# A change to a kernel

A Trainium2 kernel in raw Bass. Each change is traced through the code before it is run; then its result is given, and at the end why.

## The inputs

From the reference program:

~~~python
D_MODEL = 1024
BATCH = 1
SEQ = 256
DEPTH = 2
N_MIXERS = 2
EPS = 1e-6
A_HEADS = 16
A_KV_HEADS = 4
A_HEAD_DIM = D_MODEL // A_HEADS
A_GROUP = A_HEADS // A_KV_HEADS
A_QKV_DIM = (A_HEADS + 2 * A_KV_HEADS) * A_HEAD_DIM
WINDOW = 128
ROPE_THETA = 10000.0
B_HEADS = 8
B_HEAD_DIM = D_MODEL // B_HEADS
B_KEY_DIM = B_HEADS * B_HEAD_DIM
B_IN_DIM = 4 * B_KEY_DIM + 2 * B_HEADS
CONV_WIDTH = 4
CHUNK = 64
D_FF = 3584
N_EXPERTS = 8
TOP_K = 2
kernel_name = "hybrid_swa_sink_gdn_moe"
_drawn_inputs = setup_inputs
def setup_inputs(seed: int = 0) -> dict:
    key = jax.random.key(seed)
    ks = iter(jax.random.split(key, 32))
    n_a = (DEPTH + 1) // 2
    n_b = DEPTH // 2
    def normal(shape, scale):
        return jax.random.normal(next(ks), shape, jnp.float32) * scale
    def gain(shape):
        return 1.0 + 0.02 * jax.random.normal(next(ks), shape, jnp.float32)
    x = jax.random.normal(next(ks), (BATCH, SEQ, D_MODEL), jnp.float32)
    dt = jnp.exp(jax.random.uniform(next(ks), (n_b, B_HEADS), jnp.float32, math.log(1e-3), math.log(1e-1)))
    dt_bias = dt + jnp.log(-jnp.expm1(-dt))
    a_log = jnp.log(jax.random.uniform(next(ks), (n_b, B_HEADS), jnp.float32, 1.0, 16.0))
    return {
        'x': x,
        'a_norm': gain((n_a, D_MODEL)),
        'a_w_qkv': normal((n_a, D_MODEL, A_QKV_DIM), D_MODEL ** -0.5),
        'a_b_qkv': normal((n_a, A_QKV_DIM), 0.02),
        'a_sinks': normal((n_a, A_HEADS), 1.0),
        'a_w_o': normal((n_a, A_HEADS * A_HEAD_DIM, D_MODEL), (A_HEADS * A_HEAD_DIM) ** -0.5),
        'f_norm': gain((n_a, D_MODEL)),
        'f_w_gate': normal((n_a, D_MODEL, D_FF), D_MODEL ** -0.5),
        'f_w_up': normal((n_a, D_MODEL, D_FF), D_MODEL ** -0.5),
        'f_w_down': normal((n_a, D_FF, D_MODEL), D_FF ** -0.5),
        'b_norm': gain((n_b, D_MODEL)),
        'b_w_in': normal((n_b, D_MODEL, B_IN_DIM), D_MODEL ** -0.5),
        'b_conv_w': normal((n_b, CONV_WIDTH, 3 * B_KEY_DIM), CONV_WIDTH ** -0.5),
        'b_a_log': a_log,
        'b_dt_bias': dt_bias,
        'b_o_norm': gain((n_b, B_HEAD_DIM)),
        'b_w_o': normal((n_b, B_KEY_DIM, D_MODEL), B_KEY_DIM ** -0.5),
        'm_norm': gain((n_b, D_MODEL)),
        'm_w_router': normal((n_b, D_MODEL, N_EXPERTS), D_MODEL ** -0.5),
        'm_w_gate': normal((n_b, N_EXPERTS, D_MODEL, D_FF), D_MODEL ** -0.5),
        'm_w_up': normal((n_b, N_EXPERTS, D_MODEL, D_FF), D_MODEL ** -0.5),
        'm_w_down': normal((n_b, N_EXPERTS, D_FF, D_MODEL), D_FF ** -0.5),
        'final_norm': gain((D_MODEL,)),
    }
def setup_inputs(seed=0):
    import zlib
    import numpy as np
    out = dict(_drawn_inputs(seed))
    spreads = {}
    factors = {}
    for name, (base, spread) in spreads.items():
        noise = np.random.default_rng([zlib.crc32(name.encode()), seed]).standard_normal(out[name].shape)
        drawn = base * np.exp(spread * noise) if base else spread * noise
        out[name] = __import__('jax').numpy.asarray(drawn.astype(out[name].dtype))
    for name, factor in factors.items():
        out[name] = (out[name] * factor).astype(out[name].dtype)
    return out
~~~

## The kernel

This version passes the check below. Parts that the changes do not touch are left out, as marked.

~~~python
import concourse.bass as bass
from concourse import mybir
from contextlib import ExitStack
import numpy as np
D = 1024
T = 256
TT = T // 128
KD = D // 128
F = 3584
CH = 512
NC = F // CH
E = 8
# ... lines 13 to 22 left out
RAW = 6
SPLIT = 3
SUB = 2048
# ... lines 26 to 35 left out
def per_partition_columns(a_norm, f_norm, b_norm, m_norm, conv_w, w_in, w_router):
    gains = [np.asarray(g, np.float32)[0].reshape(KD, 128).T for g in (a_norm, f_norm, b_norm, m_norm)]
    taps = np.asarray(conv_w, np.float32)[0].reshape(TAPS * 24, 128).T
    wide = np.concatenate([np.asarray(w_in, np.float32)[0][:, 4096:4112], np.asarray(w_router, np.float32)[0]], 1)
# ... lines 40 to 63 left out
def hybrid_kernel(nc, x, a_w_qkv, a_b_qkv, a_sinks, a_w_o, f_w_gate, f_w_up, f_w_down,
# ... lines 65 to 74 left out
    with ExitStack() as ctx:
# ... lines 76 to 78 left out
        def sem(name):
            if name not in sems:
                sems[name] = ctx.enter_context(nc.semaphore(name))
            return sems[name]
        sb("pad_weights", [128, 224])
        WH = sb("w_high", [128, SPLIT, SUB], f32r)
        WL = sb("w_low", [128, SPLIT, SUB], f32r)
        W = sb("w_raw", [128, RAW, SUB])
# ... lines 87 to 98 left out
        cols = col_w[:, 0:128]
# ... lines 100 to 126 left out
        with ExitStack() as c:
            cv = sb("cv", [128, 24, T], c=c)
            with ExitStack() as c2:
                WL4 = sb("w_o_low", [128, SUB], f32r, c=c2)
# ... lines 131 to 138 left out
            with ExitStack() as c2:
                WH4 = sb("w_o_high", [128, SUB], f32r, c=c2)
# ... lines 141 to 145 left out
            (ba_b, ba_a, t_a, t_b, beta, gate, gcum, egc, kdec, egn, sso, rso) = (
                sb(n, HS, c=c) for n in ("ba_b", "ba_a", "t_a", "t_b", "beta", "gate", "gcum", "egc",
                                         "kdec", "egn", "sso", "rso"))
# ... lines 149 to 200 left out
        GDN_COLS = (2, 3, 0, 1, 4, 5, 6, 7)
        def halves(s):
            return slice(HALF * s, HALF * s + HALF)
# ... lines 204 to 211 left out
        w_in = [sem(f"w_in{i}") for i in range(RAW)]
        hi_done, lo_done = sem("hi_done"), sem("lo_done")
# ... lines 214 to 234 left out
        def raw_view(slot, kind):
            if kind == "cols":
                return W[:, slot, :].rearrange("p (k c) -> p k c", k=4)
            return W[:, slot, :].rearrange("p (f c) -> p f c", f=2)
        def fetch(sp, n, r, kind, src):
# ... lines 240 to 245 stand in the diff
                act.wait_ge(w_used, n - SPLIT + 1 + r * RAW)
            nc.scalar.activation(WH[:, n % SPLIT, :], W[:, n % RAW, :], ACT.Copy).then_inc(hi_done, 1)
        def split_low(dve, n, r=0):
            dve.wait_ge(hi_done, n + 1 + r * RAW)
            nc.vector.tensor_tensor(WL[:, n % SPLIT, :], W[:, n % RAW, :], WH[:, n % SPLIT, :].bitcast(f32),
                                    ALU.subtract).then_inc(lo_done, 1)
        def high_low(n, blocks):
            w = "p (k c) -> p k c"
            return (WH[:, n % SPLIT, :].rearrange(w, k=blocks), WL[:, n % SPLIT, :].rearrange(w, k=blocks))
# ... lines 255 to 258 left out
        def col_src(w, cb, half):
            return w.rearrange("(k p) c -> p k c", p=128)[:, 4 * half:4 * half + 4, cb * CH:(cb + 1) * CH]
        block = ctx.enter_context(nc.Block())
        @block.sync
        def _(sp):
            def fetch_cols(n, w, blocks):
                for cb in range(blocks):
                    for half in range(2):
                        fetch(sp, n, 0, "cols", col_src(w, cb, half))
                        n += 1
            def ffn_stream(n0, r0, gate, up, down, loop_r):
# ... lines 270 to 276 left out
                for i, (w, half) in enumerate(((g, 0), (g, 1), (u, 0), (u, 1))):
                    fetch(sp, n0 + i, r0, "cols", block_of(w, half, 0))
                with sp.Fori(0, NC - 1) as i:
                    r = loop_r(i)
                    for k, (w, half) in enumerate(((g, 0), (g, 1), (u, 0), (u, 1))):
                        fetch(sp, n0 + 4 + k, r, "cols", block_of(w, half, i + 1))
                    for half in range(2):
                        fetch(sp, n0 + 8 + half, r, "rows", d[:, ds(4 * i + 2 * half, 2), :])
                for half in range(2):
                    fetch(sp, n0 + SUBS_FFN - 2 + half, r0, "rows", d[:, 4 * (NC - 1) + 2 * half:4 * (NC - 1) + 2 * half + 2, :])
            x_v = x[0].rearrange("(t p) d -> p t d", p=128)
            for t in range(TT):
                sp.dma_start(h[:, t], x_v[:, t]).then_inc(sem(f"x_in{t}"), 16)
            sp.dma_start(cst[:, 0:128], consts[:, 0:128]).then_inc(sem("ident_in"), 16)
# ... lines 291 to 296 stand in the diff
                for half in range(2):
                    for cb in range(2):
                        fetch(sp, base["att"] + 6 + 2 * half + cb, 0, "cols", col_src(a_w_o[0], cb, half))
            if "ffn" in stages:
                ffn_stream(base["ffn"], 0, f_w_gate, f_w_up, f_w_down, lambda i: i)
            if "gdn" in stages:
                for c, cb in enumerate(GDN_COLS):
                    for half in range(2):
                        fetch(sp, base["gdn"] + 2 * c + half, 0, "cols", col_src(b_w_in[0], cb, half))
                fetch_cols(base["gdn"] + 16, b_w_o[0], D // CH)
            if "moe" in stages:
                n0 = base["moe"]
                def fetch_block(n, r, m):
                    if n >= RAW:
                        sp.wait_ge(lo_done, n - RAW + 1 + r * RAW)
                    sp.dma_start(W[:, n % RAW, :], m_w_blocks[m] if isinstance(m, int) else m_w_blocks[ds(m, 1)].rearrange("a p c -> p (a c)"))\
                        .then_inc(w_in[n % RAW], 16)
                def job(j, e):
                    for k in range(4):
                        fetch_block(n0 + k, j * NC, e * SUBS_FFN + k)
                    with sp.Fori(0, NC - 1) as i:
# ... lines 318 to 323 left out
                with sp.Fori(0, E * NC - 1) as q:
# ... lines 325 to 328 left out
                sp.wait_ge(sem("jobs_done"), 1)
                njobs = sp.value_load(jobs[0:1, NJ:NJ + 1], min_val=E, max_val=JOBS)
                with sp.Fori(E, JOBS) as j:
                    with sp.If(j < njobs):
                        e = sp.value_load(jobs[0:1, ds(j + 1, 1)], min_val=0, max_val=E - 1)
                        job(j, e)
            out_v = out[0].rearrange("(t p) d -> p t d", p=128)
            for t in range(TT):
                sp.wait_ge(sem("fin_done"), t + 1)
                sp.dma_start(out_v[:, t], fin[:, t]).then_inc(sem("stored"), 16)
            sp.wait_ge(sem("stored"), 16 * TT)
        @block.gpsimd
        def _(pool):
# ... lines 342 to 347 left out
            def norm(name):
                n = norm_no[name]
                for t in range(TT):
                    s = slice(t, t + 1)
# ... lines 352 to 360 left out
            def list_jobs():
# ... lines 362 to 369 left out
                link(G.tensor_tensor(offs[:], opos[:], iota8, ALU.subtract))
# ... lines 371 to 421 left out
            def deltanet_pool():
# ... lines 423 to 427 left out
                for t in range(TT):
                    G.tensor_tensor(E_[:, t], over_heads(C("mask_t"), BH), per_head(gcum[:, t], 128), ALU.subtract)\
# ... lines 430 to 463 left out
                for l in range(2, LEVELS):
# ... lines 465 to 472 left out
                    if l == 4:
                        G.tensor_tensor(k_tok[:, 0], k_tok[:, 0], per_head(kdec[:, 0], BD), ALU.mult).then_inc(sem("kd_done"), 1)
# ... lines 475 to 484 left out
            for st in ("att", "ffn", "gdn", "moe"):
                if st not in stages:
                    continue
                norm(st)
                if st == "att":
                    pool.wait_ge(w_in[1], 16)
                    pool.dma_start(bias[:], a_b_qkv[0].partition_broadcast(128)).then_inc(loaded_att, 16)
                    pool.dma_start(sinks[:], a_sinks[0].partition_broadcast(128)).then_inc(loaded_att, 16)
                    pool.wait_ge(lo_done, base["att"] + 4)
# ... lines 494 to 498 left out
                if st != "gdn":
                    continue
# ... lines 501 to 503 left out
        def _(act):
# ... lines 505 to 512 left out
            def small_high():
                act.wait_ge(sem("cols_in"), 16)
                nc.scalar.activation(sw[:, :, 0], small_w, ACT.Copy).then_inc(sem("swH_done"), 1)
# ... lines 516 to 523 left out
            def turn(name, scaled):
# ... lines 525 to 527 left out
                for b in range(4):
                    act.wait_ge(xt_ps, 4 * m + b + 1)
                    for kk in range(2):
                        k = 2 * b + kk
                        scale = cols[:, 8 * NORM_COL[name] + k:8 * NORM_COL[name] + k + 1] if scaled else 1.0
                        last = nc.scalar.activation(xH[:, k, :], PS[:, 4 + b, 256 * kk:256 * kk + 256], ACT.Copy, scale=scale)
# ... lines 534 to 538 left out
            def turn_tile(name, t):
                b0, m = TILE_BANK[name, t], TILE_NO[name, t]
                for b in range(2):
                    act.wait_ge(sem("tile_ps"), 2 * m + b + 1)
                    nc.scalar.activation(xH[:, 4 * b:4 * b + 4, 128 * t:128 * t + 128],
                                         PS[:, b0 + b, :].rearrange("p (k c) -> p k c", k=4), ACT.Copy).then_inc(sem("tile_high"), 1)
            def attention(n0):
                f0 = base["ffn"]
                def evict_qk(i, t, bank):
                    act.wait_ge(sem("qkT_ps"), 2 * i + t + 1)
                    b = (8, 0, 4)[i]
                    nc.scalar.activation(qkT[:, b:b + 4, 128 * t:128 * t + 128], PS[:, bank, :].rearrange("p (b c) -> p b c", b=4),
                                         ACT.Copy, scale=1.0 if i == 0 else AD ** -0.5).then_inc(sem("qkT_done"), 1)
                def exps(a):
# ... lines 553 to 556 left out
                    for hh in range(AG):
                        last = nc.scalar.activation(prob[:, a % 2, hh, 0:nk], PS[:, 2 + 2 * (a % 2) + hh % 2, hh // 2 * nk:hh // 2 * nk + nk],
                                                    ACT.Exp, bias=negm[:, a, hh:hh + 1])
                    last.then_inc(sem("exp_done"), 1)
                def sink_exp(a):
                    act.wait_ge(sem("sink_in"), a + 1)
                    nc.scalar.activation(sink_e[:, a], sink_e[:, a], ACT.Exp).then_inc(sem("sink_exp"), 1)
                def probs_out(a):
# ... lines 565 to 567 left out
                        act.wait_ge(sem("pv_ps"), a - 1)
                    nc.scalar.activation(probT[:, a % 2, 0:AG * (t + 1), :],
                                         PS[:, 6:7 + t, :].rearrange("p b (n q) -> p (b n) q", q=128), ACT.Copy)\
                        .then_inc(sem("probT_done"), 1)
                def o_high(half, t):
                    act.wait_ge(sem("tile_ps"), 2 * half + t + 1)
# ... lines 574 to 580 stand in the diff
                small_high()
                act.wait_ge(sem("ident_in"), 16)
                nc.scalar.activation(eyeR[:], ident, ACT.Copy)
                act.wait_ge(sem("cst_in"), 16)
                nc.scalar.activation(maskR[:], over_heads(C("att"), 2), ACT.Copy).then_inc(sem("mask_in"), 1)
                for n in range(3, 6):
                    split_high(act, n0 + n)
                evict_qk(0, 0, 4)
                evict_qk(0, 1, 5)
                split_high(act, n0 + 6)
# ... lines 591 to 633 left out
            def ffn(n0):
# ... lines 635 to 638 left out
                def turned(c):
                    for t in range(TT):
                        act.wait_ge(sem("f_turn_ps"), 2 * c + t + 1)
                        nc.scalar.activation(faH[:, t], PS[:, 6 + t, :].rearrange("p (f q) -> p f q", f=4), ACT.Copy)\
# ... lines 643 to 656 left out
            def deltanet(n0):
# ... lines 658 to 668 left out
                def first_tap(c):
                    act.wait_ge(w_used, n0 + 2 * c + 2)
                    cb = GDN_COLS[c]
                    for f in range(4):
                        w = 32 + 24 * (TAPS - 1) + 4 * cb + f
                        last = nc.scalar.activation(cv[:, 4 * cb + f, :], PS[:, 2 * (c % 2) + f // 2, T * (f % 2):T * (f % 2) + T],
                                                    ACT.Copy, scale=cols[:, w:w + 1])
                    last.then_inc(sem("tap0_done"), 1)
                def silu(c):
                    act.wait_ge(sem("taps_done"), c + 1)
                    cb = GDN_COLS[c]
                    nc.scalar.activation(cv[:, 4 * cb:4 * cb + 4, :], cv[:, 4 * cb:4 * cb + 4, :], ACT.Silu)\
# ... lines 681 to 690 left out
                def turned_back(j):
                    dst = (kT, qT)[j // 2][:, 4 * (j % 2):4 * (j % 2) + 4, :]
                    act.wait_ge(sem("tT_ps"), j + 1)
                    nc.scalar.activation(dst, PS[:, A:A + 2, :].rearrange("p b (n q) -> p (b n) q", q=T), ACT.Copy)\
                        .then_inc(sem("tT_done"), 1)
                def decay_exp(t):
                    act.wait_ge(sem("decay_in"), t + 1)
                    nc.scalar.activation(E_[:, t], E_[:, t], ACT.Exp).then_inc(sem("decay_done"), 1)
# ... lines 699 to 702 left out
                act.wait_ge(sem("gate_in"), 1)
                link(nc.scalar.activation(t_a[:], t_a[:], ACT.Exp))
                nc.scalar.activation(t_a[:], t_a[:], ACT.Ln, bias=1.0)
                nc.scalar.activation(beta[:], ba_b[:], ACT.Exp, scale=-1.0)
                nc.scalar.activation(nega[:], hpar[:, 0], ACT.Exp).then_inc(sem("gate_exp"), 1)
# ... lines 708 to 714 stand in the diff
                squares(0)
                split_high(act, n0 + 7)
                silu(1)
# ... lines 718 to 724 stand in the diff
                silu(2)
                split_high(act, n0 + 10)
                first_tap(3)
                decay_exp(1)
                squares(2)
# ... lines 730 to 741 left out
                def v_evict(c):
# ... lines 743 to 745 left out
                    nc.scalar.activation(v_tok[:, :, h0:h0 + 4, :], PS[:, b:b + 2, :].rearrange("p t (n d) -> p t n d", d=BD), ACT.Copy)\
# ... lines 747 to 757 left out
                def left(l, t):
                    n = 2 * (l - 1) + t
                    act.wait_ge(sem("yn_ps"), n + 1)
                    nc.scalar.activation(Y[0:HALF, t], half_bank((CC, B)[t], 0), ACT.Copy).then_inc(sem("y_left"), 1)
                def new_x(l, t):
# ... lines 763 to 765 left out
                        act.wait_ge(sem("xf_zero"), 1)
                    for s in range(2):
                        dst = X[halves(s), t] if l < LEVELS - 1 else XF[halves(s), t, :, halves(s)]
                        last = nc.scalar.activation(dst, half_bank(A, s), ACT.Copy)
                    last.then_inc(sem("x_done"), 1)
                for l in range(1, LEVELS):
# ... lines 772 to 782 stand in the diff
                for t in range(TT):
                    act.wait_ge(sem("x12_ps"), t + 1)
                    nc.scalar.activation(XF[0:HALF, t, :, HALF:128], PS[0:HALF, (CC, B)[t] + 1, :].rearrange("p (n q) -> p n q", q=HALF),
                                         ACT.Copy).then_inc(sem("x12_done"), 1)
                for k, (dst, b) in enumerate(((x0_s, Z), (s1_s, A), (x1_s, A))):
                    act.wait_ge(sem("scan_ps"), 2 * k + 1)
                    nc.scalar.activation(dst[:, 0:4, :], pair(b)[:, 0:4, :], ACT.Copy).then_inc(sem("scan_left"), 1)
                    if k == 0:
                        act.wait_ge(w_in[(n0 + 19) % RAW], 16 * ((n0 + 19) // RAW + 1))
                        nc.scalar.activation(WH4[:], W[:, (n0 + 19) % RAW, :], ACT.Copy).then_inc(hi_done, 1)
# ... lines 793 to 803 left out
            def experts(n0):
                act.dma_start(w_fin[:], bcast(final_norm)).then_inc(sem("w_fin_in"), 16)
                def rows_high(t):
                    act.wait_ge(xs_done, TT * norm_no["moe"] + t + 1)
                    nc.scalar.activation(xsH[:, t], xs[:, t], ACT.Copy).then_inc(sem("xsH_done"), 1)
                def all_gate_high(t):
# ... lines 810 to 813 left out
                    nc.scalar.activation(ysH[:, CH * t:CH * t + CH], PS[:, 2 + t, :], ACT.Copy).then_inc(sem("all_gate_high"), 1)
# ... lines 815 to 826 left out
                for b in range(2):
                    act.wait_ge(sem("gathered_ps"), b + 1)
                    nc.scalar.activation(xH[:, 4 * b:4 * b + 4, 0:128], PS[:, 6 + b, :].rearrange("p (k c) -> p k c", k=4), ACT.Copy)\
# ... lines 830 to 833 left out
                nc.scalar.activation(w1[:], gap[:], ACT.Exp).then_inc(sem("gap_exp"), 1)
                def turned_in(j):
                    act.wait_ge(sem("gather_ps"), j + 1)
                    for b in range(2):
                        last = nc.scalar.activation(xH[:, 4 * b:4 * b + 4, 0:128], PS[:, 5 + b, :].rearrange("p (k c) -> p k c", k=4), ACT.Copy)
# ... lines 839 to 842 left out
                def turned(q):
                    act.wait_ge(sem("m_turn_ps"), q + 1)
                    nc.scalar.activation(maH[:], PS[:, 4, :].rearrange("p (f q) -> p f q", f=4), ACT.Copy)\
                        .then_inc(sem("m_high_done"), 1)
                def y_out(j):
                    act.wait_ge(w_used, n0 + 4 + (j + 1) * NC * RAW)
                    act.wait_ge(sem("y_stored"), 16 * Y_CLEAR + 16 * j)
                    nc.scalar.activation(ys[:].rearrange("p (b n) -> p b n", b=2), PS[:, 2:4, :], ACT.Copy).then_inc(sem("ys_out"), 1)
                def y_high(n, r):
                    act.wait_ge(w_used, n + r * RAW)
                    nc.scalar.activation(ysH[:].rearrange("p (b n) -> p b n", b=2), PS[:, 2:4, :], ACT.Copy)\
# ... lines 854 to 900 left out
                ffn(base["ffn"])
            if "gdn" in stages:
                deltanet(base["gdn"])
            if "moe" in stages:
                experts(base["moe"])
            norm("fin")
        @block.tensor
        def _(pe):
            pe.wait_ge(sem("ident_in"), 16)
            def turn(name, src, ready, value):
                m = turn_no[name]
                pe.wait_ge(ready, value)
                for b in range(4):
                    for kk in range(2):
                        for t in range(TT):
                            k = 2 * b + kk
                            last = nc.tensor.transpose(PS[:, 4 + b, 256 * kk + 128 * t:256 * kk + 128 * t + 128],
                                                       src[:, t, 128 * k:128 * k + 128], ident)
# ... lines 919 to 921 left out
            def tokens_by_columns(name, n, bank, cb):
                for half in range(2):
                    pe.wait_ge(lo_done, n + half + 1)
                    wh, wl = high_low(n + half, 4)
                    for t in range(TT):
                        for kk in range(4):
                            k = 4 * half + kk
                            if cb == 0 and t == 0:
# ... lines 930 to 933 left out
            def small_projection(o, t, which):
                width = which.stop - which.start
                for k in range(KD):
                    c = slice(128 * t, 128 * t + 128)
# ... lines 938 to 940 left out
            def turn_tile(name, src, t, ready, value):
                b0 = TILE_BANK[name, t]
                pe.wait_ge(ready, value)
                for b in range(2):
                    for kk in range(4):
                        k = 4 * b + kk
                        last = nc.tensor.transpose(PS[:, b0 + b, 128 * kk:128 * kk + 128], src[:, t, 128 * k:128 * k + 128], ident)
                    last.then_inc(sem("tile_ps"), 1)
            def attention(n0):
# ... lines 950 to 959 stand in the diff
                                   wh[:, kk], wl[:, kk], k == 0, k == KD - 1)
                    if t == 1:
                        last.then_inc(w_used, 1)
                    elif half == 1:
                        last.then_inc(sem("piece_ps"), 1)
# ... lines 965 to 970 left out
                def scores(a):
# ... lines 972 to 980 left out
                    for hh in range(AG):
                        hd = AG * g + hh
                        r = slice(64 * (hd % 2), 64 * (hd % 2) + 64)
# ... lines 984 to 1017 left out
                def out_piece(half, t, cb, bank):
                    n = n0 + 6 + 2 * half + cb
                    pe.wait_ge(lo_done, n + 1)
# ... lines 1021 to 1089 left out
            def ffn(n0):
                def first_gate(half, t):
                    pe.wait_ge(lo_done, n0 + half + 1)
                    pe.wait_ge(sem("tile_low"), 2 * TILE_NO["ffn", t] + half + 1)
                    wh, wl = high_low(n0 + half, 4)
                    for kk in range(4):
                        k = 4 * half + kk
                        last = mm3(PS[:, t, :], xH[:, k, 128 * t:128 * t + 128], xL[:, k, 128 * t:128 * t + 128],
                                   wh[:, kk], wl[:, kk], k == 0, k == KD - 1)
                    if t:
                        last.then_inc(w_used, 1)
# ... lines 1101 to 1108 stand in the diff
                    for half in range(2):
                        pe.wait_ge(lo_done, n + half + 1 + r * RAW)
                        if half == 0 and free is not None:
                            pe.wait_ge(free, value)
                        wh, wl = high_low(n + half, 4)
# ... lines 1114 to 1126 left out
                def down(n, r, c):
                    for half in range(2):
                        pe.wait_ge(lo_done, n + half + 1 + r * RAW)
# ... lines 1130 to 1147 left out
            def deltanet(n0):
                A, B, CC, Z = 4, 6, 2, 0
                turn("gdn", xs, xs_done, 2 * (norm_no["gdn"] + 1))
                def conv(c, half):
                    n = n0 + 2 * c + half
                    pe.wait_ge(lo_done, n + 1)
# ... lines 1154 to 1156 left out
                    for f in range(4):
                        for kk in range(4):
# ... lines 1159 to 1161 left out
                            col = slice(128 * f, 128 * f + 128)
# ... lines 1163 to 1165 left out
                def tokens(c):
                    cb = GDN_COLS[c]
# ... lines 1168 to 1175 left out
                    for t in range(TT):
                        for hh in range(4):
                            last = nc.tensor.transpose(PS[:, b + t, 128 * hh:128 * hh + 128],
                                                       cv[:, 4 * cb + hh, 128 * t:128 * t + 128], ident)
                        last.then_inc(sem("tok_ps"), 1)
                def turn_back(j):
                    src = (k_tok, q_tok)[j // 2]
                    pe.wait_ge(sem("tok_done"), 2 * j + 2)
                    for hh in range(4):
                        for t in range(TT):
                            col = T * (hh % 2) + 128 * t
                            last = nc.tensor.transpose(PS[:, A + hh // 2, col:col + 128], src[:, t, 4 * (j % 2) + hh, :], ident)
# ... lines 1188 to 1195 left out
                def key_key(t):
                    c = slice(128 * t, 128 * t + 128)
                    heads(A, lambda o, hh: nc.tensor.matmul(o, kT[:, hh, c], kT[:, hh, c], start=True, stop=True)).then_inc(sem("kk_ps"), 1)
                def key_query(t, b):
                    c = slice(128 * t, 128 * t + 128)
                    heads(b, lambda o, hh: nc.tensor.matmul(o, kT[:, hh, c], qT[:, hh, c], start=True, stop=True)).then_inc(sem("kq_ps"), 1)
                def gate_piece(c, half, t, k0, k1):
                    n = n0 + 12 + 2 * c + half
                    pe.wait_ge(lo_done, n + 1)
# ... lines 1205 to 1208 left out
                                   wh[:, kk], wl[:, kk], k == 0, k == KD - 1)
                    if t == TT - 1 and k1 == 4:
                        last.then_inc(w_used, 1)
                conv(0, 0)
                conv(0, 1)
# ... lines 1214 to 1227 stand in the diff
                pe.wait_ge(sem("gcum_done"), 1)
                gate_rows(0, B)
                conv(2, 1)
                tokens(1)
                pe.wait_ge(sem("tok_done"), 2)
# ... lines 1233 to 1374 left out
                def project(t, i, bank):
# ... lines 1376 to 1379 left out
                    if t == 0:
                        pe.wait_ge(lo_done, n0 + 17 + i)
# ... lines 1382 to 1401 left out
            def logits(t):
                pe.wait_ge(sem("swL_done"), 1)
                pe.wait_ge(sem("tile_low"), 2 * TILE_NO["moe", t] + 2)
                small_projection(PS[:, 4 + t, 0:2 * E], t, slice(16, 16 + E)).then_inc(sem("logit_ps"), 1)
            def experts(n0):
                def all_gate(t, half):
                    pe.wait_ge(lo_done, n0 + half + 1)
# ... lines 1409 to 1416 left out
                def gather(t):
                    pe.wait_ge(sem("xsL_done"), t + 1)
                    pe.wait_ge(sem("pick0_done"), t + 1)
                    for k in range(KD):
                        o = PS[:, 6 + k // 4, 128 * (k % 4):128 * (k % 4) + 128]
                        c = slice(128 * k, 128 * k + 128)
# ... lines 1423 to 1428 left out
                nc.tensor.matmul(PS[:, 4, 64:64 + E], C("before"), sel[:, 0], start=True, stop=True).then_inc(sem("place_ps"), 1)
# ... lines 1430 to 1436 left out
                nc.tensor.matmul(PS[:, 5, 64:64 + E], C("before"), sel[:, 1], start=False, stop=True)
# ... lines 1438 to 1441 left out
                for t in range(TT):
                    pe.wait_ge(sem("all_gate_low"), t + 1)
                    cols_t = slice(CH * t, CH * t + CH)
# ... lines 1445 to 1448 left out
                def gate_up(n, r, bank):
                    for half in range(2):
                        pe.wait_ge(lo_done, n + half + 1 + r * RAW)
# ... lines 1452 to 1462 left out
                def down(n, r, first, last_chunk):
                    for half in range(2):
                        pe.wait_ge(lo_done, n + half + 1 + r * RAW)
# ... lines 1466 to 1555 left out
        def _(dve):
# ... lines 1557 to 1562 left out
            def small_low():
                dve.wait_ge(sem("swH_done"), 1)
                V.tensor_tensor(sw[:, :, 1], small_w, sw[:, :, 0].bitcast(f32), ALU.subtract).then_inc(sem("swL_done"), 1)
# ... lines 1566 to 1570 left out
            def turn(name, scaled):
                m = turn_no[name]
                for b in range(4):
                    dve.wait_ge(xh_done, 4 * m + b + 1)
                    for kk in range(2):
                        k = 2 * b + kk
                        scale = cols[:, 8 * NORM_COL[name] + k:8 * NORM_COL[name] + k + 1] if scaled else 1.0
                        last = V.scalar_tensor_tensor(out=xL[:, k, :], in0=PS[:, 4 + b, 256 * kk:256 * kk + 256], scalar=scale,
                                                      in1=xH[:, k, :].bitcast(f32), op0=ALU.mult, op1=ALU.subtract)
                    last.then_inc(xl_done, 1)
            def add_to_h(bank, t, cb):
                return V.tensor_tensor(h[:, t, cb * CH:(cb + 1) * CH], PS[:, bank, :], h[:, t, cb * CH:(cb + 1) * CH], ALU.add)
            def turn_tile(name, t):
                b0, m = TILE_BANK[name, t], TILE_NO[name, t]
                for b in range(2):
                    dve.wait_ge(sem("tile_high"), 2 * m + b + 1)
                    k = slice(4 * b, 4 * b + 4)
                    c = slice(128 * t, 128 * t + 128)
                    V.tensor_tensor(xL[:, k, c], PS[:, b0 + b, :].rearrange("p (k c) -> p k c", k=4), xH[:, k, c].bitcast(f32),
                                    ALU.subtract).then_inc(sem("tile_low"), 1)
            def attention(n0):
# ... lines 1592 to 1598 stand in the diff
                small_low()
                split_low(dve, n0 + 2)
                dve.wait_ge(loaded_att, 32)
                dve.wait_ge(sem("cst_in"), 16)
                link(V.tensor_scalar(nsinks[:], sinks[:], -1.0, None, ALU.mult))
                cos = C("cos").rearrange("p (t d) -> p t d", t=TT)
                sin = C("sin").rearrange("p (t a d) -> p t a d", t=TT, a=2)
                def biased(i, t):
                    cb = (2, 0, 1)[i]
# ... lines 1608 to 1613 left out
                    link(V.tensor_tensor(qkv[:, t, 0:w], PS[:, bank, 0:w], bias[:, cb * CH:cb * CH + w], ALU.add))
                    if i == 0:
                        V.tensor_tensor(vals[:, t, :, 0:AD], PS[:, bank, w:CH].rearrange("p (g d) -> p g d", g=AKV),
                                        bias[:, cb * CH + w:cb * CH + CH].rearrange("p (g d) -> p g d", g=AKV), ALU.add)
# ... lines 1618 to 1660 left out
                def o_low(half, t):
                    dve.wait_ge(sem("tile_high"), 2 * half + t + 1)
                    k, c = slice(4 * half, 4 * half + 4), slice(128 * t, 128 * t + 128)
                    V.tensor_tensor(xL[:, k, c], PS[:, 0, :].rearrange("p (k c) -> p k c", k=4), xH[:, k, c].bitcast(f32),
                                    ALU.subtract).then_inc(sem("tile_low"), 1)
                def added(half, t, cb):
                    if t:
                        dve.wait_ge(w_used, n0 + 6 + 2 * half + cb + 1)
                    else:
                        dve.wait_ge(sem("piece_ps"), 3 + 2 * half + cb + 1)
                    bank = 2 + 2 * t + cb if half else 0
                    add_to_h(bank, t, cb).then_inc(h_done if half and cb else sem("piece_read"), 1)
# ... lines 1673 to 1743 left out
            def ffn(n0):
# ... lines 1745 to 1749 left out
                def turned(c):
                    for t in range(TT):
                        dve.wait_ge(sem("f_high_done"), 2 * c + t + 1)
                        V.tensor_tensor(faL[:, t], PS[:, 6 + t, :].rearrange("p (f q) -> p f q", f=4), faH[:, t].bitcast(f32),
                                        ALU.subtract).then_inc(sem("f_low_done"), 1)
# ... lines 1755 to 1782 left out
            def deltanet(n0):
# ... lines 1784 to 1788 left out
                def taps(c):
                    dve.wait_ge(sem("tap0_done"), c + 1)
                    cb = GDN_COLS[c]
                    for j in range(1, TAPS):
                        for f in range(4):
                            w = 32 + 24 * (TAPS - 1 - j) + 4 * cb + f
                            o = cv[:, 4 * cb + f, j:T]
                            at = T * (f % 2)
                            last = V.scalar_tensor_tensor(out=o, in0=PS[:, 2 * (c % 2) + f // 2, at:at + T - j], scalar=cols[:, w:w + 1],
# ... lines 1798 to 1814 left out
                    dve.wait_ge(sem("kk_ps"), t + 1)
                    for s in range(2):
                        last = V.tensor_tensor(Uc[halves(s), t], pair(A)[halves(s), :, halves(s)], E_[halves(s), t, :, halves(s)], ALU.mult)
                    last.then_inc(sem("u_done"), 1)
                    V.tensor_tensor(U12[0:HALF, t], pair(A)[0:HALF, :, HALF:128], E_[0:HALF, t, :, HALF:128], ALU.mult)\
                        .then_inc(sem("u_read"), 1)
# ... lines 1821 to 1827 stand in the diff
                link(V.tensor_reduce(ba_a[:], ba[:, :, 1], AX.X, ALU.add))
                link(V.tensor_tensor(ba_a[:], ba_a[:], hpar[:, 1].unsqueeze(1).broadcast_to([128, TT, BH]), ALU.add))
                link(V.tensor_scalar(t_b[:], ba_a[:], -1.0, None, ALU.mult))
                V.tensor_tensor(t_a[:], ba_a[:], t_b[:], ALU.min).then_inc(sem("gate_in"), 1)
                split_low(dve, n0 + 5)
                dve.wait_ge(sem("gate_exp"), 1)
                V.tensor_scalar(beta[:], beta[:], 1.0, None, ALU.add)
                link(V.scalar_tensor_tensor(out=t_b[:], in0=ba_a[:], scalar=0.0, in1=t_a[:], op0=ALU.max, op1=ALU.add))
                V.scalar_tensor_tensor(out=gate[:], in0=t_b[:], scalar=-1.0, in1=nega[:].unsqueeze(1).broadcast_to([128, TT, BH]),
                                       op0=ALU.mult, op1=ALU.mult)
# ... lines 1838 to 1844 stand in the diff
                normed(0)
                split_low(dve, n0 + 7)
# ... lines 1847 to 1853 stand in the diff
                normed(1)
                split_low(dve, n0 + 9)
                split_low(dve, n0 + 10)
                taps(3)
                normed(2)
                split_low(dve, n0 + 11)
# ... lines 1860 to 1877 left out
                for t in range(TT):
                    dve.wait_ge(sem("m0t_ps"), t + 1)
                    for s in range(2):
                        last = V.tensor_tensor(Y[halves(s), t], eyes(s), half_bank((CC, B)[t], s), ALU.subtract)
                    last.then_inc(sem("y0_done"), 1)
                for l in range(1, LEVELS):
                    for t in range(TT):
                        dve.wait_ge(sem("y_ps"), 2 * (l - 1) + t + 1)
                        for s in range(2):
                            last = V.tensor_tensor(Zt[halves(s), t], eyes(s), half_bank((CC, B)[t], s), ALU.subtract)
                        last.then_inc(sem("zt_done"), 1)
# ... lines 1889 to 1899 stand in the diff
                    V.tensor_scalar(Zt[HALF:128, t], PS[HALF:128, (CC, B)[t], :].rearrange("p (n q) -> p n q", q=HALF), -1.0, None, ALU.mult)\
                        .then_inc(sem("cross_done"), 1)
                def right(k, dst, b):
                    dve.wait_ge(sem("scan_ps"), 2 * k + 2)
                    V.tensor_copy(dst[:, 4:8, :], pair(b)[:, 4:8, :]).then_inc(sem("scan_right"), 1)
                def gated(t, b):
                    dve.wait_ge(sem("rso_done"), t + 1)
                    if t == 0:
                        dve.wait_ge(sem("zw_done"), 1)
                    for hh in range(BH):
                        zh = z[:, t, BD * hh:BD * hh + BD]
# ... lines 1911 to 1916 stand in the diff
                    dve.wait_ge(sem("ks_ps"), hg + 1)
                    hs = slice(4 * hg, 4 * hg + 4)
                    V.tensor_tensor(v_tok[:, 1, hs, :], v_tok[:, 1, hs, :], pair(B)[:, hs, :], ALU.add).then_inc(sem("r_done"), 1)
                right(2, x1_s, A)
                gated(0, CC)
                turn_tile("gdn_o", 0)
                gated(1, Z)
                dve.wait_ge(hi_done, n0 + 20)
                V.tensor_tensor(WL4[:], W[:, (n0 + 19) % RAW, :], WH4[:].bitcast(f32), ALU.subtract).then_inc(lo_done, 1)
                turn_tile("gdn_o", 1)
                dve.wait_ge(sem("o_proj_ps"), 1)
                for cb in range(2):
                    last = add_to_h(CC + cb, 0, cb)
                last.then_inc(h_done, 1)
            def experts(n0):
# ... lines 1932 to 1937 left out
                def rows_low(t):
                    dve.wait_ge(sem("xsH_done"), t + 1)
                    V.tensor_tensor(xsL[:, t], xs[:, t], xsH[:, t].bitcast(f32), ALU.subtract).then_inc(sem("xsL_done"), 1)
                def all_gate_low(t):
                    dve.wait_ge(sem("all_gate_high"), t + 1)
                    c = slice(CH * t, CH * t + CH)
                    V.tensor_tensor(ysL[:, c], PS[:, 2 + t, :], ysH[:, c].bitcast(f32), ALU.subtract).then_inc(sem("all_gate_low"), 1)
# ... lines 1945 to 1955 left out
                def first_slots(t):
# ... lines 1957 to 1962 left out
                    if t:
                        V.tensor_copy(total[:], PS[:, 4 + t, 72:72 + E])
                        V.tensor_tensor(gap[:], top[:, :, 1], top[:, :, 0], ALU.subtract).then_inc(sem("placed"), 1)
# ... lines 1966 to 1972 left out
                for cb in range(2):
                    last = add_to_h(cb, 1, cb)
# ... lines 1975 to 1986 left out
                for b in range(2):
                    dve.wait_ge(sem("gathered_high"), b + 1)
                    V.tensor_tensor(xL[:, 4 * b:4 * b + 4, 0:128], PS[:, 6 + b, :].rearrange("p (k c) -> p k c", k=4),
                                    xH[:, 4 * b:4 * b + 4, 0:128].bitcast(f32), ALU.subtract).then_inc(sem("gathered_low"), 1)
# ... lines 1991 to 1993 left out
                def picks(e, shift):
                    for t in range(TT):
                        last = V.tensor_scalar(pick[:, t], C("iota")[:, shift] if isinstance(shift, slice)
# ... lines 1997 to 2000 left out
                def turned_in(j):
                    dve.wait_ge(sem("gather_high"), j + 1)
                    for b in range(2):
                        last = V.tensor_tensor(xL[:, 4 * b:4 * b + 4, 0:128], PS[:, 5 + b, :].rearrange("p (k c) -> p k c", k=4),
                                               xH[:, 4 * b:4 * b + 4, 0:128].bitcast(f32), ALU.subtract)
# ... lines 2006 to 2015 left out
                def add(c, e):
                    dve.wait_ge(sem("back_ps"), c + 1)
                    dve.wait_ge(sem("added"), 4 * (LAST + 1) + 4 * c)
                    for t in range(TT):
                        for b in range(2):
                            col = slice(CH * b, CH * b + CH)
# ... lines 2022 to 2027 left out
                def y_low(c):
                    dve.wait_ge(sem("ys_high"), c + 1)
                    V.tensor_tensor(ysL[:].rearrange("p (b n) -> p b n", b=2), PS[:, 2:4, :],
                                    ysH[:].bitcast(f32).rearrange("p (b n) -> p b n", b=2), ALU.subtract).then_inc(sem("ys_low"), 1)
# ... lines 2032 to 2035 left out
                def turned(q):
                    dve.wait_ge(sem("m_high_done"), q + 1)
                    V.tensor_tensor(maL[:], PS[:, 4, :].rearrange("p (f q) -> p f q", f=4), maH[:].bitcast(f32),
                                    ALU.subtract).then_inc(sem("m_low_done"), 1)
# ... lines 2040 to 2061 left out
                picks(LAST, slice(0, 128))
# ... lines 2063 to 2078 left out
                with dve.Fori(E, JOBS) as j:
                    with dve.If(j < njobs):
                        r0 = j * NC
                        e = dve.value_load(jobs[0:1, ds(j + 1, 1)], min_val=0, max_val=E - 1)
                        picks(e, slice(128, 256))
# ... lines 2084 to 2112 left out
_INS = ['x', 'a_w_qkv', 'a_b_qkv', 'a_sinks', 'a_w_o', 'f_w_gate', 'f_w_up', 'f_w_down',
        'b_w_in', 'b_a_log', 'b_dt_bias', 'b_o_norm', 'b_w_o', 'f_norm', 'm_norm', 'm_w_blocks', 'final_norm']
def expert_blocks(gate, up, down):
    g = gate.reshape(E, 2, 4, 128, NC, CH).transpose(0, 4, 1, 3, 2, 5).reshape(E, NC, 2, 128, SUB)
    u = up.reshape(E, 2, 4, 128, NC, CH).transpose(0, 4, 1, 3, 2, 5).reshape(E, NC, 2, 128, SUB)
    d = down.reshape(E, NC, 2, 2, 128, D).transpose(0, 1, 2, 4, 3, 5).reshape(E, NC, 2, 128, SUB)
    blocks = np.zeros((E * NC + 1, 6, 128, SUB), np.float32)
    blocks[:E * NC, 0:2] = g.reshape(E * NC, 2, 128, SUB)
    blocks[:E * NC, 2:4] = u.reshape(E * NC, 2, 128, SUB)
    blocks[1:, 4:6] = d.reshape(E * NC, 2, 128, SUB)
    return blocks.reshape(6 * (E * NC + 1), 128, SUB)
# ... lines 2124 to 2142 left out
~~~

## The check

Each version is built for the chip and then run in the instruction-level simulator with its race detector on. The run must end, and the outputs must be finite and agree with the reference within bounds. A version can fail by a data race, a semaphore race, a deadlock, NaN or inf, wrong values, a read of memory that it has not written, or a refusal by the build. The simulator fills memory that was never written with NaN and refuses most reads of bytes that still belong to an earlier tile.

## Change 1, to the kernel above

~~~diff
--- before.py
+++ after.py
@@ -240,6 +240,20 @@
             if n >= RAW:
                 sp.wait_ge(lo_done, n - RAW + 1 + r * RAW)
             sp.dma_start(raw_view(n % RAW, kind), src).then_inc(w_in[n % RAW], 16)
+        HALF_SUB = SUB // 2
+        def fetch_first(sp, src):
+            view = raw_view(0, "cols")
+            sp.dma_start(view[:, 0:2], src[:, 0:2]).then_inc(sem("ident_in"), 16)
+            sp.dma_start(view[:, 2:4], src[:, 2:4]).then_inc(w_in[0], 16)
+        def first_high(act):
+            act.wait_ge(sem("ident_in"), 32)
+            nc.scalar.activation(WH[:, 0, 0:HALF_SUB], W[:, 0, 0:HALF_SUB], ACT.Copy).then_inc(sem("first_high"), 1)
+            act.wait_ge(w_in[0], 16)
+            nc.scalar.activation(WH[:, 0, HALF_SUB:SUB], W[:, 0, HALF_SUB:SUB], ACT.Copy).then_inc(hi_done, 1)
+        def first_low(dve):
+            for ready, done, c in ((sem("first_high"), sem("first_low"), slice(0, HALF_SUB)), (hi_done, lo_done, slice(HALF_SUB, SUB))):
+                dve.wait_ge(ready, 1)
+                nc.vector.tensor_tensor(WL[:, 0, c], W[:, 0, c], WH[:, 0, c].bitcast(f32), ALU.subtract).then_inc(done, 1)
         def split_high(act, n, r=0):
             act.wait_ge(w_in[n % RAW], 16 * (n // RAW + 1) + r * 16)
             if n >= SPLIT:
@@ -291,6 +305,9 @@
             if "att" in stages:
                 for i, cb in enumerate((2, 0, 1)):
                     for half in range(2):
+                        if (i, half) == (0, 0):
+                            fetch_first(sp, col_src(a_w_qkv[0], cb, half))
+                            continue
                         fetch(sp, base["att"] + 2 * i + half, 0, "cols", col_src(a_w_qkv[0], cb, half))
                         if (i, half) == (1, 0):
                             sp.dma_start(cst[:, 128:], consts[:, 128:]).then_inc(sem("cst_in"), 16)
@@ -574,7 +591,7 @@
                     nc.scalar.activation(xH[:, 4 * half:4 * half + 4, 128 * t:128 * t + 128],
                                          PS[:, 0, :].rearrange("p (k c) -> p k c", k=4), ACT.Copy).then_inc(sem("tile_high"), 1)
                 norm("att")
-                split_high(act, n0)
+                first_high(act)
                 turn("att", True)
                 split_high(act, n0 + 1)
                 split_high(act, n0 + 2)
@@ -708,7 +725,7 @@
                 silu(0)
                 split_high(act, n0 + 6)
                 first_tap(1)
-                act.wait_ge(sem("gcum_ps"), 1)
+                act.wait_ge(sem("gates_ps"), 2)
                 gp = PS[:, B, 96:128].rearrange("p (a t h) -> p a t h", a=2, t=TT)
                 nc.scalar.activation(gcum[:], gp[:, 0], ACT.Copy)
                 nc.scalar.activation(egc[:], gp[:, 0], ACT.Exp).then_inc(sem("gcum_done"), 1)
@@ -718,7 +735,7 @@
                 split_high(act, n0 + 8)
                 first_tap(2)
                 act.wait_ge(sem("kdec_in"), 1)
-                nc.scalar.activation(kdec[:], kdec[:], ACT.Exp).then_inc(sem("kdec_exp"), 1)
+                nc.scalar.activation(kdec[:], kdec[:], ACT.Exp).then_inc(sem("gate_exp"), 1)
                 decay_exp(0)
                 squares(1)
                 split_high(act, n0 + 9)
@@ -772,11 +789,12 @@
                     for t in range(TT):
                         left(l, t)
                         new_x(l, t)
+                    if l == 1:
+                        split_high(act, n0 + 16)
                     if l == 2:
                         gate_silu(1)
-                        split_high(act, n0 + 16)
-                        split_high(act, n0 + 17)
-                        split_high(act, n0 + 18)
+                    if l in (3, 4):
+                        split_high(act, n0 + 14 + l)
                 for j in range(2):
                     act.wait_ge(sem("tg_ps"), j + 1)
                     nc.scalar.activation((kT, qT)[j][:, :, 128:256], pair(Z), ACT.Copy).then_inc(sem("tg_done"), 1)
@@ -950,10 +968,15 @@
                 turn("att", xs, xs_done, 2 * (norm_no["att"] + 1))
                 def qkv_piece(i, half, t, bank):
                     n = n0 + 2 * i + half
-                    pe.wait_ge(lo_done, n + 1)
+                    if n:
+                        pe.wait_ge(lo_done, n + 1)
+                    else:
+                        pe.wait_ge(sem("first_low"), 1)
                     wh, wl = high_low(n, 4)
                     for kk in range(4):
                         k = 4 * half + kk
+                        if n == 0 and kk == 2:
+                            pe.wait_ge(lo_done, 1)
                         if i == 0 and t == 0:
                             x_ready("att", k)
                         last = mm3(PS[:, bank, :], xH[:, k, 128 * t:128 * t + 128], xL[:, k, 128 * t:128 * t + 128],
@@ -1101,8 +1124,8 @@
                 x0 = TT * norm_no["ffn"]
                 turn_tile("ffn", xs, 0, xs_done, x0 + 1)
                 first_gate(0, 0)
+                first_gate(1, 0)
                 turn_tile("ffn", xs, 1, xs_done, x0 + 2)
-                first_gate(1, 0)
                 first_gate(0, 1)
                 first_gate(1, 1)
                 def gate_up(n, r, bank, free, value):
@@ -1214,14 +1237,14 @@
                 pe.wait_ge(sem("swL_done"), 1)
                 for t in range(TT):
                     last = small_projection(PS[:, B, 32 * t:32 * t + 32], t, slice(0, 16))
-                last.then_inc(sem("ba_ps"), 1)
+                last.then_inc(sem("gates_ps"), 1)
                 conv(1, 0)
                 conv(1, 1)
                 pe.wait_ge(sem("gate_done"), 1)
                 for i, m in enumerate(("tri", "ones")):
                     last = nc.tensor.matmul(PS[:, B, 96 + 16 * i:112 + 16 * i], C(m), gate[:].rearrange("p t h -> p (t h)"),
                                             start=True, stop=True)
-                last.then_inc(sem("gcum_ps"), 1)
+                last.then_inc(sem("gates_ps"), 1)
                 tokens(0)
                 conv(2, 0)
                 pe.wait_ge(sem("kdec_in"), 1)
@@ -1592,7 +1615,7 @@
                 norm("att")
                 f0 = base["ffn"]
                 V.memset(vals[:, :, :, AD:AD + 1], 1.0)
-                split_low(dve, n0)
+                first_low(dve)
                 dve.wait_ge(sem("cols_in"), 16)
                 turn("att", True)
                 split_low(dve, n0 + 1)
@@ -1821,7 +1844,7 @@
                 split_low(dve, n0 + 3)
                 split_low(dve, n0 + 4)
                 taps(0)
-                dve.wait_ge(sem("ba_ps"), 1)
+                dve.wait_ge(sem("gates_ps"), 1)
                 dve.wait_ge(loaded_gdn, 48)
                 ba = PS[:, B, 0:64].rearrange("p (t s w h) -> p t w h s", t=TT, s=2, w=2)
                 V.tensor_reduce(ba_b[:], ba[:, :, 0], AX.X, ALU.add)
@@ -1838,7 +1861,7 @@
                 V.reciprocal(beta[:], beta[:]).then_inc(sem("gate_done"), 1)
                 split_low(dve, n0 + 6)
                 taps(1)
-                dve.wait_ge(sem("gcum_ps"), 1)
+                dve.wait_ge(sem("gates_ps"), 2)
                 dve.wait_ge(sem("gcum_done"), 1)
                 V.tensor_tensor(kdec[:], PS[:, B, 112:128].rearrange("p (t h) -> p t h", t=TT), gcum[:], ALU.subtract)\
                     .then_inc(sem("kdec_in"), 1)
@@ -1847,7 +1870,7 @@
                 exponent(0, B)
                 split_low(dve, n0 + 8)
                 taps(2)
-                dve.wait_ge(sem("kdec_exp"), 1)
+                dve.wait_ge(sem("gate_exp"), 2)
                 V.tensor_tensor(kdec[:], kdec[:], beta[:], ALU.mult)
                 V.tensor_scalar(egn[:], egc[:], -1.0, None, ALU.mult).then_inc(sem("kdec_done"), 1)
                 exponent(1, A)
@@ -1889,11 +1912,8 @@
                     for t in range(TT if l < LEVELS - 1 else 0):
                         dve.wait_ge(sem("yn_ps"), 2 * (l - 1) + t + 1)
                         V.tensor_copy(Y[HALF:128, t], half_bank((CC, B)[t], 1)).then_inc(sem("y_right"), 1)
-                    if l == 2:
-                        split_low(dve, n0 + 16)
-                        split_low(dve, n0 + 17)
-                    if l == 3:
-                        split_low(dve, n0 + 18)
+                    if l in (2, 4):
+                        split_low(dve, n0 + 15 + l // 2)
                 for t in range(TT):
                     dve.wait_ge(sem("cross_ps"), t + 1)
                     dve.wait_ge(sem("xn_ps"), 2 * (LEVELS - 2) + t + 1)
@@ -1911,6 +1931,7 @@
                         last = V.scalar_tensor_tensor(out=zh, in0=pair(b)[:, hh, :], scalar=rso[:, t, hh:hh + 1], in1=zh,
                                                       op0=ALU.mult, op1=ALU.mult)
                     last.then_inc(sem("o_read"), 1)
+                split_low(dve, n0 + 18)
                 right(0, x0_s, Z)
                 right(1, s1_s, A)
                 for hg in range(2):
~~~

### Trace

1. The hunks in order.
 - After `fetch`: adds `HALF_SUB` = 1024, `fetch_first` (two DMAs into `W` slot 0, on `ident_in` and `w_in[0]`), `first_high` (`WH` slot 0 in two halves, `first_high` then `hi_done`) and `first_low` (`WL` slot 0, `first_low` then `lo_done`).
 - Sync stream: piece (0, 0) goes through `fetch_first`.
 - Act attention: `split_high(act, n0)` becomes `first_high`.
 - Act deltanet: waits `gates_ps` 2 instead of `gcum_ps` 1; the `kdec` exp increments `gate_exp` instead of `kdec_exp`.
 - Act level loop: splits 16, 17, 18 move to levels 1, 3, 4.
 - PE `qkv_piece`: piece 0 waits `first_low`, then `lo_done` 1 at kk = 2.
 - PE ffn: `first_gate(1, 0)` moves before the second `turn_tile`.
 - PE deltanet: `ba_ps` and `gcum_ps` merge into `gates_ps`.
 - Vector: `first_low`, `gates_ps` 1 and 2, `gate_exp` 2, splits 16 and 17 at levels 2 and 4, split 18 after the levels.

2. Bytes of the first piece. The view is "p (k c) -> p k c" with k = 4, so each k block is 512 columns. `view[:, 0:2]` is columns 0 to 1023 and `view[:, 2:4]` is 1024 to 2047. These match `W[:, 0, 0:HALF_SUB]` and the other half. Source `src[:, 0:2]` is the matching two blocks. Shapes agree, and together the halves cover the slot once.

3. Does the first piece keep every count? `w_in[0]` still gets 16 for piece 0, so piece 6 waits for 16 * 2 = 32 as before. `hi_done` rises once, after the second half; `lo_done` likewise. `split_low(n0 + 1)` waits `hi_done` 2 and `split_high(3)` waits `w_used` 1, both unchanged in meaning. Piece 6's fetch overwrites slot 0 after `lo_done` 1, when both vector subtractions, issued in order on one engine, have completed; the first subtraction has its own earlier increment, and strict FIFO covers the pair. Act's reads of slot 0 precede `hi_done` 1, on which vector waited. Counts hold.

4. PE's reads of the half piece. With n = 0, kk = 0 and 1 use `wh[:, 0:2]`, written before `first_low` reached 1. At kk = 2 PE waits `lo_done` 1, which follows the second half of `WL`, itself after `hi_done` 1. For t = 1 the same waits pass immediately. `n` is 0 only if `base["att"]` is 0, as piece 0 of the whole stream. The `if n` test and slot 0 are consistent with that.

5. Who waits on `ident_in` now? Before, one DMA incremented it:
 `sp.dma_start(cst[:, 0:128], consts[:, 0:128]).then_inc(sem("ident_in"), 16)`.
 After the change a second one follows on the same queue:
 `sp.dma_start(view[:, 0:2], src[:, 0:2]).then_inc(sem("ident_in"), 16)`.
 The first is issued, then `fetch_first` is the first item of the attention stream, with no wait shown between the two. Both are in flight and the total reaches 32.
 Act waits 32 in `first_high`, which only the full sum of both meets, so that wait is sound. Its later `act.wait_ge(sem("ident_in"), 16)` follows that 32 and is redundant.
 The tensor block, however, still opens with `pe.wait_ge(sem("ident_in"), 16)`, and the diff does not touch it. Can 16 be reached without all of `cst[:, 0:128]`?

6. Testing that question. The Trainium skill's DMA page says each transfer's engines finish independently, each posting its own part of the 16, and that with two DMAs in flight on one semaphore a wait can pass before the earlier has fully landed, since the later one's increments fill the count. It also says completion is not FIFO per issuing engine. So for the identity load of 128 partitions, 16 engines add 1 each; for the weight half, 16 engines add 1 each. A state of 12 from the identity and 4 from the weights meets PE's 16 while four engines' partitions of the identity are still missing. Could a later PE wait cover it? `turn("att", xs, xs_done, ...)` waits on `xs_done`, which comes from the norm over `h`, loaded by the `x_in` DMAs; nothing printed there involves the identity. The first transposes read `ident` right after. In the printed path, Act's 32 reaches PE only through `first_high` and later increments; `turn` on PE precedes `qkv_piece` and so has no such ordering. Nothing printed closes it: PE's 16 can be met by different increments.

7. The merged compute semaphores, for contrast. `gates_ps`: both increments come from TensorE matmuls, in program order, and matmuls complete in order; vector waits 1 after the small projection, Act and vector wait 2 after the "ones" matmul. The second matmul sits behind `gate_done`, which itself follows vector's wait for 1. `gate_exp`: the first increment on `nega`, the second on `kdec`, both Act, strict FIFO; vector waits 1, then 2. The second also stands behind `kdec_in`, which vector raises after its wait for 1. No ambiguity in either.

8. Moved splits in deltanet. Act's piece 16 at level 1 needs `w_used` n0 + 14, so pieces up to n0 + 13, the first gate block. The PE lines between are left out, so this cannot be fully closed. Pieces 17 and 18 at levels 3 and 4 need n0 + 15 and n0 + 16, after `gate_silu(1)` at level 2. Vector's 16 at level 2 and 17 at level 4 wait on `hi_done` n0 + 17 and n0 + 18, raised at Act's levels 1 and 3. Piece 18 on vector precedes `right(0, ...)`, and Act raises it at level 4, before its scan waits. The `lo_done` order 16, 17, 18, then 19 through `WL4` is kept. No cycle is visible.

9. ffn reorder. `first_gate(1, 0)` needs `lo_done` n0 + 2 and `tile_low` 2 * TILE_NO + 2, which belong to tile 0, transposed just before. It accumulates in bank 0 with k = 4 to 7 after k = 0 to 3. The accumulation merely runs uninterrupted, and tile 1's transposes follow. The engines feeding `tile_low` for tile 0 do not depend on tile 1 in the printed lines.

10. Weighing. The arithmetic, counts and the compute semaphore merges hold; the unseen PE part of deltanet is a small residue. The fault met first is at the start of the run: PE's wait for 16 on `ident_in`, now fed by two unordered DMAs totalling 32. It is present on every schedule as an ambiguous wait, whatever the actual timing. The data hazard on `ident` follows from the same wait, so a semaphore race is the forecast, with a data race as the nearest alternative.

Verdict before the run: it fails with a semaphore race (chance of passing: 6 in 100).

### Result

The version failed with a semaphore race.

~~~text
SemaphoreRace: PE (I-1784) waits for semaphore $120 ident_in >= 16, which can be met by SP (I-54) (incremented it to 16) and also by SP (I-55) (incremented it to 32): on hardware the wait may pass after either.
~~~

## Trying a fix

Steps 5 and 6 found it: I-54 loads `cst[:, 0:128]`, I-55 the half piece, and PE's I-1784 waits for 16 of their 32. PE must count both. Act's later wait for 16 has the same slip; 32 cures both without another semaphore.

~~~diff
--- before.py
+++ after.py
@@ -597,5 +597,5 @@
                 split_high(act, n0 + 2)
                 small_high()
-                act.wait_ge(sem("ident_in"), 16)
+                act.wait_ge(sem("ident_in"), 32)
                 nc.scalar.activation(eyeR[:], ident, ACT.Copy)
                 act.wait_ge(sem("cst_in"), 16)
@@ -925,5 +925,5 @@
         @block.tensor
         def _(pe):
-            pe.wait_ge(sem("ident_in"), 16)
+            pe.wait_ge(sem("ident_in"), 32)
             def turn(name, src, ready, value):
                 m = turn_no[name]
~~~

With 32 as the whole total, neither DMA alone meets a wait, and `ident` has landed before any transpose. SP issues both loads without waiting for PE, so the higher count adds no cycle; a run without attention would never reach 32. A waiter on `ident_in` in left-out lines could still be ambiguous. The reordered ffn and the moved splits rest partly on unseen lines, so a hidden deadlock remains possible, but passing is likelier. Chance of passing: 77 in 100.

The patched version passed the check.

The run confirms that waits for 32 pass the check; on a chip the patched version was not run. The patch cures the fault and keeps the change, but gives up an overlap: the identity transposes now wait for the weight half too. "PE must count both" is too strong: SP could wait for 16 before `fetch_first`. Act's later wait does not have "the same slip": its 32 in `first_high` precedes it. That edit was not tested alone.

## Why change 1 failed

The Trainium skill's DMA page gives the rule that decides the case: the engines of a transfer finish independently, so with two DMAs in flight on one semaphore the later one's increments can fill the count early.

In the kernel before the change the identity load was the only printed increment of `ident_in`, so 16 meant that load alone.

On a chip, PE could transpose with `ident` partly unlanded, giving wrong values (not run).

The trace in hindsight. Steps 5 and 6 decided it. Step 5 rightly found Act's later wait for 16 redundant, since `first_high` has already waited for 32 on that engine; the message names only PE. The result does not turn on step 6's question whether a later PE wait covers the gap: the message reports the wait, not a read of `ident`. Step 8 rested on left-out PE lines of the level loop; the patched version differs only in the two waits and ends its run, so those moved splits hold in the simulator, as do steps 7 and 9.

To carry over. When a DMA is added to a semaphore that another DMA already increments, find every wait on it in every engine's stream: while both can be in flight, of the waits on that semaphore only one for their full sum shows that a given one of them has landed.
